# A change to a kernel

A Trainium2 kernel in raw Bass. Each change is traced through the code before it is run; then its result is given, and at the end why.

## The inputs

From the reference program:

~~~python
D_MODEL = 1024
BATCH = 1
SEQ = 256
DEPTH = 2
CHUNK = 64
N_META = 16
SB_HEADS = 8
SB_HEAD_DIM = 64
SB_WIDTH = SB_HEADS * SB_HEAD_DIM
CONV_CH = D_MODEL // 2
CONV_K = 31
D_FF = 2816
Q_BLOCK = 128
NORM_EPS = 1e-6
LN_EPS = 1e-5
IN_SIZES = [SB_WIDTH, SB_WIDTH, SB_WIDTH, CONV_CH, CONV_CH, D_MODEL, D_MODEL]
IN_SPLITS = [int(s) for s in np.cumsum(IN_SIZES)[:-1]]
IN_WIDTH = int(sum(IN_SIZES))
N_MIXERS = 4
RMS_EPS = 1e-6
D_FF_2 = ((8 * D_MODEL // 3 + 255) // 256) * 256
DA_HEAD_DIM = 64
DA_HEADS = D_MODEL // (2 * DA_HEAD_DIM)
DA_QBLOCK = 128
RT_HEADS = 4
RT_KEY_DIM = D_MODEL // RT_HEADS
RT_VAL_DIM = 2 * RT_KEY_DIM
RT_CHUNK = 128
SG_WIDTH = 3 * D_MODEL
SG_GROUPS = 8
SG_CHUNK = 128
LRU_WIDTH = ((4 * D_MODEL // 3 + 255) // 256) * 256
LRU_BLOCK = 128
LRU_BLOCKS = LRU_WIDTH // LRU_BLOCK
CONV_WIDTH = 4
RG_C = 8.0
_drawn_inputs = setup_inputs
def setup_inputs(seed=0):
    out = dict(first_inputs(seed))
    for name, value in second_inputs(seed + 1).items():
        if name != "x":
            out[name + "_2"] = value
    return out
def setup_inputs(seed=0):
    import zlib
    import numpy as np
    out = dict(_drawn_inputs(seed))
    spreads = {}
    factors = {'ffn1_norm_2': 3.791,
     'ffn2_norm_2': 5.923,
     'da_q_gain_2': 4.668,
     'da_k_gain_2': 5.247,
     'da_subln_2': 10.688,
     'rt_subln_2': 58.0}
    for name, (base, spread) in spreads.items():
        noise = np.random.default_rng([zlib.crc32(name.encode()), seed]).standard_normal(out[name].shape)
        drawn = base * np.exp(spread * noise) if base else spread * noise
        out[name] = __import__('jax').numpy.asarray(drawn.astype(out[name].dtype))
    for name, factor in factors.items():
        out[name] = (out[name] * factor).astype(out[name].dtype)
    return out
~~~

## The kernel

This version passes the check below. Parts that the changes do not touch are left out, as marked.

~~~python
import math
from contextlib import ExitStack
import numpy as np
import concourse.bass as bass
from concourse import mybir
D = 1024
KD = D // 128
META = 16
SEQ = 256
T = META + SEQ
FF = 2816
FT = FF // 128
# ... lines 13 to 15 left out
RING = 4
# ... lines 17 to 26 left out
PHASES = ["ffn", "mix", "ffn", "ffn", "mix", "ffn", "final", "ffn", "da", "ffn", "ffn", "rt", "ffn"]
FINAL = PHASES.index("final")
LAST_MIX = FINAL - 2
STREAM = {
    "ffn": [(2 * FT, K8), (2 * KD, K11)],
    "mix": [(36, K8), (8, K8), (8, K8)],
    "da": [(24, K8), (8, K8)],
# ... lines 34 to 36 left out
ACCS = {"ffn": 2 * FT, "mix": 36 + 16, "da": 16, "rt": 32, "final": 0}
def bases():
    out, p, p8, p11, a, f = [], 0, 0, 0, 0, 0
    for kind in PHASES:
        out.append(dict(P=p, P8=p8, P11=p11, A=a, F=f))
        for count, cols in STREAM[kind]:
            p += count
            if cols == K8:
                p8 += count
            else:
                p11 += count
# ... lines 48 to 51 left out
COLS = [c for kind in PHASES for count, c in STREAM[kind] for _ in range(count)]
# ... lines 53 to 55 left out
def norm_count(y):
    return y if y <= FINAL else y - 1
# ... lines 58 to 69 left out
A_SLOT, B_SLOT, V_SLOT, Q_SLOT, K_SLOT, G_SLOT = 12, 16, 8, 0, 4, 20
# ... lines 71 to 91 left out
def build(nc, w8, w11, xT, small, cst, lam, outT):
# ... lines 93 to 98 left out
    with ctx:
        def sb(name, shape, dt=f32, where=None):
            return (where or ctx).enter_context(nc.sbuf_tensor(name, shape, dt))
        def sem(name):
            return ctx.enter_context(nc.semaphore(name))
# ... lines 104 to 110 left out
        ssq = sb("ssq", [128, T])
# ... lines 112 to 120 left out
        gain = sb("gain", [128, len(PHASES), KD])
# ... lines 122 to 133 left out
        with ExitStack() as area:
# ... lines 135 to 144 left out
            gsq = sb("gsq", [128, 2, T], f32, area)
            gssq = sb("gssq", [128, T], f32, area)
        with ExitStack() as area:
            proj = sb("proj", [128, 36, T], f32, area)
            cpad = sb("cpad", [128, CH, CPAD + T], f32, area)
            qk = sb("qk", [128, 16, T], f32r, area)
            v_hi = sb("v_hi", [128, 3, 512], f32r, area)
            v_lo = sb("v_lo", [128, 3, 512], f32r, area)
            ez = sb("ez", [128, SW], f32, area)
            nlk = sb("nlk", [128, SW], f32, area)
            ex = sb("ex", [128, SW], f32, area)
            lk_hi = sb("lk_hi", [128, 2, SW], f32r, area)
            lk_lo = sb("lk_lo", [128, SW], f32r, area)
            at_hi = sb("at_hi", [128, 2, SW], f32r, area)
            at_lo = sb("at_lo", [128, 2, SW], f32r, area)
            ao_hi = sb("ao_hi", [128, 4, T], f32r, area)
            ao_lo = sb("ao_lo", [128, 4, T], f32r, area)
            tprod = sb("tprod", [128, TAP_RING, T], f32, area)
            mask_r = sb("mask_r", [128, 2 * MASKED], f32r, area)
        with ExitStack() as area:
            dist = sb("dist", [128, 384], f32, area)
            dist_r = sb("dist_r", [128, 384], f32r, area)
            slope_r = sb("slope_r", [128, DA_HEADS, 128], f32r, area)
            dqk = sb("dqk", [128, 2, 2, SEQ], f32, area)
            dsq = sb("dsq", [128, 2, SEQ], f32, area)
            drq = sb("drq", [128, 2, SEQ], f32, area)
            dn = sb("dn", [128, 2, SEQ], f32, area)
            dn_hi = sb("dn_hi", [128, 2, SEQ], f32r, area)
            dn_lo = sb("dn_lo", [128, 2, SEQ], f32r, area)
            dR = sb("dR", [128, 4], f32, area)
            dv_hi = sb("dv_hi", [128, 2, 512], f32r, area)
            dv_lo = sb("dv_lo", [128, 2, 512], f32r, area)
            dw_hi = sb("dw_hi", [128, OWN, K8], f32r, area)
            dw_lo = sb("dw_lo", [128, OWN, K8], f32r, area)
            dp = sb("dp", [128, 2, 384], f32, area)
            dst = sb("dst", [128, 16], f32, area)
            dt1 = sb("dt1", [128, 384], f32, area)
            da_ = sb("da_", [128, 384], f32, area)
            dT_hi = sb("dT_hi", [128, 2, 384], f32r, area)
            dT_lo = sb("dT_lo", [128, 2, 384], f32r, area)
            do_ = sb("do_", [128, 2, SEQ], f32, area)
            dosq = sb("dosq", [128, 2, SEQ], f32, area)
            dro = sb("dro", [128, 2, SEQ], f32, area)
            don = sb("don", [128, 2, SEQ], f32, area)
            dy_hi = sb("dy_hi", [128, DA_HEADS, SEQ], f32r, area)
            dy_lo = sb("dy_lo", [128, DA_HEADS, SEQ], f32r, area)
        with ExitStack() as area:
            rdist = sb("rdist", [128, 384], f32, area)
            rqk = sb("rqk", [128, 2, 4, SEQ], f32, area)
            rqk_hi = sb("rqk_hi", [128, 2, 4, SEQ], f32r, area)
            rqk_lo = sb("rqk_lo", [128, 2, 4, SEQ], f32r, area)
            rR = sb("rR", [128, 4], f32, area)
            rv_hi = sb("rv_hi", [128, 2, 512], f32r, area)
            rv_lo = sb("rv_lo", [128, 2, 512], f32r, area)
            rdec = sb("rdec", [128, 384], f32, area)
            rat = sb("rat", [128, 384], f32, area)
            rat_hi = sb("rat_hi", [128, 384], f32r, area)
            rat_lo = sb("rat_lo", [128, 384], f32r, area)
            ro = sb("ro", [128, 16, SEQ], f32, area)
            rosq = sb("rosq", [128, 4, SEQ], f32, area)
            rosum = sb("rosum", [128, 3, SEQ], f32, area)
            rro = sb("rro", [128, SEQ], f32, area)
            rg = sb("rg", [128, 2, SEQ], f32, area)
            rsg = sb("rsg", [128, 2, SEQ], f32, area)
            rp = sb("rp", [128, 2, SEQ], f32, area)
            ry = sb("ry", [128, 2, 16, SEQ], f32r, area)
            ry_hi, ry_lo = ry[:, 0, :, :], ry[:, 1, :, :]
        bank = [ctx.enter_context(nc.psum_tensor(f"bank{i}", [128, 512], f32)) for i in range(6)]
        pair67 = ctx.enter_context(nc.psum_tensor("bank67", [128, 2, 512], f32))
        bank += [pair67[:, 0, :], pair67[:, 1, :]]
        NORM = bank[7]
        raw_loaded = [sem(f"raw_loaded{i}") for i in range(RING)]
        hi_ready, lo_ready, panel_used = sem("hi_ready"), sem("lo_ready"), sem("panel_used")
        a_evac = sem("a_evac")
        second_half, ffn_gate_done, out_step = sem("second_half"), sem("ffn_gate_done"), sem("out_step")
        h_done, u_hi_ready, u_ready = sem("h_done"), sem("u_hi_ready"), sem("u_ready")
        sq_done, ssq_done = sem("sq_done"), sem("ssq_done")
        norm_full, log_done, R_ready, eps_set = (sem(s) for s in ("norm_full", "log_done", "R_ready", "eps_set"))
        gains_joined, R_joined = sem("gains_joined"), sem("R_joined")
        gsq_done, gssq_done, R_sq_ready, R2_mean, R2_log, R2_ready = (
            sem(s) for s in ("gsq_done", "gssq_done", "R_sq_ready", "R2_mean", "R2_log", "R2_ready"))
        silu_done, prod_done = sem("silu_done"), sem("prod_done")
        hid_hi_ready, hid_ready = sem("hid_hi_ready"), sem("hid_ready")
        gain_loaded, mean_loaded, const_loaded, const_r = (
# ... lines 229 to 234 stand in the diff
        ysum_step, mu_full, yc_done, ysq_done = (sem(s) for s in ("ysum_step", "mu_full", "yc_done", "ysq_done"))
        var_full, r2_done, yn_done, ysilu = (sem(s) for s in ("var_full", "r2_done", "yn_done", "ysilu"))
        ysq_sum = sem("ysq_sum")
        co_hi_ready, co_ready, m_done = (sem(s) for s in ("co_hi_ready", "co_ready", "m_done"))
        m_hi_ready, m_ready, gate_done = (sem(s) for s in ("m_hi_ready", "m_ready", "gate_done"))
        r2_log, d_ro_log, d_rq_log, r_ro_log = (
            sem(s) for s in ("r2_log", "d_ro_log", "d_rq_log", "r_ro_log"))
        qk_hi_ready, qk_ready, vt_full, v_hi_ready, v_ready = (
            sem(s) for s in ("qk_hi_ready", "qk_ready", "vt_full", "v_hi_ready", "v_ready"))
        z_full, az_done, e_done, l_done, nlk_done = (
            sem(s) for s in ("z_full", "az_done", "e_done", "l_done", "nlk_done"))
        lk_hi_ready, lk_ready, c_full = (sem(s) for s in ("lk_hi_ready", "lk_ready", "c_full"))
        at_hi_ready, at_ready = (sem(s) for s in ("at_hi_ready", "at_ready"))
        o_full, ao_hi_ready, ao_ready = (sem(s) for s in ("o_full", "ao_hi_ready", "ao_ready"))
        d_sq_done, d_qksum, d_rq_done, d_n_done, d_n_hi, d_n_ready = (
            sem(s) for s in ("d_sq_done", "d_qksum", "d_rq_done", "d_n_done", "d_n_hi", "d_n_ready"))
        d_v_hi, d_v_ready, d_s_full, d_bias_ready = (
            sem(s) for s in ("d_v_hi", "d_v_ready", "d_s_full", "d_bias_ready"))
        d_R_full, d_R_log, d_R_ready = (sem(s) for s in ("d_R_full", "d_R_log", "d_R_ready"))
        d_nmax, d_exps, d_rec, d_c1, d_t1, d_a_done = (
            sem(s) for s in ("d_nmax", "d_exps", "d_rec", "d_c1", "d_t1", "d_a_done"))
        d_t_full, d_T_hi, d_T_ready, d_av_full, d_o_done, d_osq = (
            sem(s) for s in ("d_t_full", "d_T_hi", "d_T_ready", "d_av_full", "d_o_done", "d_osq"))
        d_osum, d_ro_done, d_on_done, d_y_hi, d_y_ready = (
            sem(s) for s in ("d_osum", "d_ro_done", "d_on_done", "d_y_hi", "d_y_ready"))
        r_vt_full, r_v_hi, r_v_ready, r_qk_hi, r_qk_ready, r_s_full = (
            sem(s) for s in ("r_vt_full", "r_v_hi", "r_v_ready", "r_qk_hi", "r_qk_ready", "r_s_full"))
        r_dec, r_at_done, r_at_hi, r_at_ready, r_av_full, r_o_done = (
            sem(s) for s in ("r_dec", "r_at_done", "r_at_hi", "r_at_ready", "r_av_full", "r_o_done"))
        r_osq, r_osum, r_ro_done, r_on_done = (sem(s) for s in ("r_osq", "r_osum", "r_ro_done", "r_on_done"))
        r_R_full, r_R_log, r_R_ready, r_osq_step = (
            sem(s) for s in ("r_R_full", "r_R_log", "r_R_ready", "r_osq_step"))
        r_silu, r_p_done, r_y_hi, r_y_ready = (sem(s) for s in ("r_silu", "r_p_done", "r_y_hi", "r_y_ready"))
        block = ctx.enter_context(nc.Block())
        def win(y):
            return slice(first_col(y), T)
        def width(y):
            return T - first_col(y)
        def products(pe, out, slot, k, x_hi, x_lo, first, last):
            w_h, w_l = whi[:, slot, k * 128:k * 128 + 128], wlo[:, slot, k * 128:k * 128 + 128]
            pe.matmul(out, w_h, x_hi, start=first, stop=False)
            pe.matmul(out, w_h, x_lo, start=False, stop=False)
            return pe.matmul(out, w_l, x_hi, start=False, stop=last)
        def joined_products(pe, out, slot, k, both, first, last):
            w_h, w_l = whi[:, slot, k * 128:k * 128 + 128], wlo[:, slot, k * 128:k * 128 + 128]
            pe.matmul(out[:, :], w_h, both, start=first, stop=False, skip_group_check=True)
            return pe.matmul(out[:, 0:SEQ], w_l, both[:, 0, :], start=False, stop=last, skip_group_check=True)
        def act_split(act, n, it=0):
            if not isinstance(it, int) or n < PANELS:
                act.wait_ge(raw_loaded[n % RING], 16 * (n // RING + 1) + 16 * it)
                if n >= RING:
                    act.wait_ge(panel_used, n - RING + 1 + RING * it)
                act.activation(whi[:, n % RING, 0:COLS[n]], raw[:, n % RING, 0:COLS[n]],
                               ACT.Copy).then_inc(hi_ready, 1)
        def dve_split(dve, n, it=0):
            if not isinstance(it, int) or n < PANELS:
                dve.wait_ge(hi_ready, n + 1 + RING * it)
                dve.tensor_tensor(wlo[:, n % RING, 0:COLS[n]], raw[:, n % RING, 0:COLS[n]],
# ... lines 293 to 298 stand in the diff
            if y == FINAL + 1 or y == len(PHASES):
                return
            if y == FINAL and f == 0:
                act.wait_ge(gains_joined, 1)
            if y == 0:
                act.wait_ge(x_loaded[f // X_TILES], 16)
            else:
                act.wait_ge(h_done, KD * y + f + 1)
            act.activation(u_hi[:, f, win(y)], h[:, f, win(y)], ACT.Copy,
                           scale=norm_gain(y, f)).then_inc(u_hi_ready, 1)
            if y == FINAL:
                if f >= 2:
                    act.wait_ge(gssq_done, f - 1)
                act.activation(gsq[:, f % 2, win(y)], h[:, f, win(y)], ACT.Square,
                               scale=gain[:, y, f:f + 1]).then_inc(gsq_done, 1)
        def dve_update(dve, y, f):
            if y == FINAL + 1 or y == len(PHASES):
                return
            dve.wait_ge(u_hi_ready, u_base(y) + f + 1)
# ... lines 318 to 323 stand in the diff
            n = norm_count(y)
# ... lines 325 to 330 stand in the diff
                if f == 0:
                    pool.wait_ge(norm_full, n)
                    pool.tensor_tensor(ssq[:, win(y)], h[:, f, win(y)], h[:, f, win(y)],
                                       ALU.mult).then_inc(ssq_done, 1)
                else:
                    pool.wait_ge(ssq_done, KD * n + f)
                    pool.tensor_tensor(sq[:, win(y)], h[:, f, win(y)], h[:, f, win(y)],
                                       ALU.mult).then_inc(sq_done, 1)
# ... lines 339 to 345 stand in the diff
                        pool.tensor_tensor(gssq[:, win(y)], (gsq[:, 0, :] if f == 1 else gssq)[:, win(y)],
                                           gsq[:, f % 2, win(y)], ALU.add).then_inc(gssq_done, 1)
        def out_sum(hd):
            return bank[3][:, SEQ:2 * SEQ] if hd < 4 else bank[4 if hd % 2 == 0 else 2][:, 0:SEQ]
        def rt_acc(t, c):
            return 4 * t + c if t < RT_HEADS else 4 * RT_HEADS + 8 * (t - RT_HEADS) + c
        def norm_step(t):
            return 0 if t <= RT_HEADS else 1
        def panel_bank(j):
            return j % (2 if j < FOUR_BANKS else 4)
        def pe_norm(pe, y):
            if y == 0:
                pe.wait_ge(mean_loaded, 16)
            pe.wait_ge(ssq_done, KD * (norm_count(y) + 1))
            if y == FINAL:
                pe.wait_ge(gssq_done, KD - 1)
                pe.matmul(NORM[:, 0:SEQ], mean_d, ssq[:, win(y)], start=True, stop=True)
                pe.matmul(NORM[:, SEQ:2 * SEQ], mean_d, gssq[:, win(y)], start=True, stop=True).then_inc(norm_full, 1)
                return
            pe.matmul(NORM[:, 0:width(y)], mean_d, ssq[:, win(y)],
                      start=True, stop=True).then_inc(norm_full, 1)
        def act_norm(act, y):
            n = norm_count(y) + 1
            if y > 0:
                act.preload_act_table_set(LN_EXP)
            act.wait_ge(norm_full, n)
            if y == FINAL:
                act.activation(L1[:, win(y)], NORM[:, 0:SEQ], ACT.Ln, bias=rms_eps).then_inc(log_done, 1)
                act.wait_ge(log_done, n)
                act.activation(R_sq[:, win(y)], L1[:, win(y)], ACT.Exp, scale=-1.0).then_inc(R_sq_ready, 1)
                act.activation(R2[:, win(y)], L1[:, win(y)], ACT.Exp, scale=-0.5).then_inc(R_ready, 1)
                act.wait_ge(R2_mean, 1)
                act_rsqrt(act, R_sq[:, win(y)], R_sq[:, win(y)], rms_eps, R2_log, 1, R2_ready)
                return
            act_rsqrt(act, R[:, win(y)], NORM[:, 0:width(y)], rms_eps, log_done, n, R_ready)
        def joined_before(y):
            ffns = sum(1 for z in range(y) if PHASES[z] == "ffn" and width(z) == SEQ)
            return ffns, (2 * KD - 1) * ffns + (KD - 1) * PHASES[:y].count("rt")
        def act_rsqrt(act, out, src, eps, log_done, count, done):
            act.activation(out, src, ACT.Ln, bias=eps).then_inc(log_done, 1)
            act.wait_ge(log_done, count)
            act.activation(out, out, ACT.Exp, scale=-0.5).then_inc(done, 1)
        products_at = [i for i, (_, k) in enumerate(POOL_ORDER) if k > 0]
        @block.sync
        def _(sp):
            sp.dma_start(raw[:, 0, 0:K8], w8[0, :, :]).then_inc(raw_loaded[0], 16)
            for i in range(X_PARTS):
                sp.dma_start(h[:, X_TILES * i:X_TILES * (i + 1), :],
                             xT[:, X_TILES * T * i:X_TILES * T * (i + 1)].rearrange("p (f t) -> p f t", t=T))\
                  .then_inc(x_loaded[i], 16)
            def panels(n0, count, src, d0, cols):
                def group(it, empty=False):
                    for j in range(1 if empty else 0, RING):
                        n = n0 + j
                        if not empty:
                            sp.wait_ge(lo_ready, n - RING + 1 + RING * it)
                        sp.dma_start(raw[:, n % RING, 0:cols], src[d0 + j + RING * it, :, :])\
                          .then_inc(raw_loaded[n % RING], 16)
                first = 1 if n0 == 0 else 0
                if first:
                    group(0, empty=True)
                with sp.Fori(first, count // RING) as it:
                    group(it)
            for y, kind in enumerate(PHASES):
                b = BASE[y]
                n, d8 = b["P"], b["P8"]
                for count, cols in STREAM[kind]:
                    if cols == K8:
                        panels(n, count, w8, d8, cols)
                        d8 += count
                    else:
                        panels(n, count, w11, b["P11"], cols)
                    n += count
            for f in range(KD):
                sp.wait_ge(h_done, KD * len(PHASES) + f + 1)
                sp.dma_start(outT[f * 128:f * 128 + 128, :], h[:, f, META:T]).then_inc(stored, 16)
            sp.wait_ge(stored, 16 * KD)
        @block.tensor
        def _(pe):
            def ffn(y):
                b, N, W = BASE[y], width(y), win(y)
                slow = y == 0
                def gate_up(it, norm=False):
                    for j in range(RING):
# ... lines 430 to 444 left out
                        if norm and y == FINAL + 1 and j == 0:
                            pe_norm(pe, FINAL)
# ... lines 447 to 453 left out
            def out_proj(y, n0, per_tile, tiles, x, ready, count, N, lag=3):
                group, joined = RING // per_tile, N == SEQ
                def tile(j, it, both):
                    pe.wait_ge(h_done, KD * (y + 1) + j - 1 + group * it)
                    for q in range(per_tile):
                        n = n0 + per_tile * j + q
                        pe.wait_ge(lo_ready, n + 1 + RING * it)
                        for k in range(tiles):
                            K, last = q * tiles + k, per_tile * tiles - 1
                            if j == 0 and (K == 0 or K > last - lag):
                                pe.wait_ge(ready, count - (lag if K == 0 else last - K))
# ... lines 465 to 476 left out
            def mix(y, l):
                b = BASE[y]
                P, A = b["P"], b["A"]
                W2, N2 = win(y + 1), width(y + 1)
# ... lines 481 to 598 left out
                pe.wait_ge(h_done, KD * (y + 1))
# ... lines 600 to 609 left out
                for f in range(2, KD):
# ... lines 611 to 613 left out
                    else:
                        pe.wait_ge(h_done, KD * (y + 1) + (f - 3 if f < 6 else f - 1))
# ... lines 616 to 627 left out
            def da(y):
# ... lines 629 to 646 left out
                def qk_sums(hd):
                    pe.wait_ge(d_sq_done, 2 * (hd + 1))
                    pe.matmul(bank[4][:, :], mean_64, dsq[:, :, :].rearrange("p a t -> p (a t)"),
# ... lines 650 to 714 left out
                for t in range(DA_HEADS):
# ... lines 716 to 727 left out
                    if t == 0:
                        for i in range(2):
                            mm = pe.matmul(bank[6][:, 2 * i:2 * i + 2], ssq[:, META + 128 * i:META + 128 * i + 128],
# ... lines 731 to 773 left out
            def rt(y):
# ... lines 775 to 791 left out
                for t in range(RT_HEADS + 2):
                    for c in range(8):
# ... lines 794 to 799 left out
                        if t == 0 and c == 1:
                            for i in range(2):
                                mm = pe.matmul(bank[6][:, 2 * i:2 * i + 2], ssq[:, META + 128 * i:META + 128 * i + 128],
# ... lines 803 to 845 left out
            for y, kind in enumerate(PHASES):
# ... lines 847 to 851 left out
                elif kind == "da":
                    da(y)
# ... lines 854 to 856 left out
        def _(act):
# ... lines 858 to 867 left out
            for f in range(KD):
                act.activation(x_square(f), h[:, f, :], ACT.Square).then_inc(x_sq_done, 1)
# ... lines 870 to 884 left out
            def ffn(y):
                b, W = BASE[y], win(y)
                if y != FINAL + 1:
# ... lines 888 to 934 left out
            def mix(y, l):
                b = BASE[y]
                P, A, H = b["P"], b["A"], SB_HEADS * l
                W2, N2 = win(y + 1), width(y + 1)
# ... lines 939 to 941 left out
                def tap_products(count):
                    for m in range(state["tap"], min(state["tap"] + count, len(products_at))):
# ... lines 944 to 961 left out
                def gate_sigmoid(i):
                    g0, count = (G_SLOT + KD + 2 * i, 22 + 2 * i) if i < 4 else (G_SLOT + 2 * i - KD, 22 + 2 * i)
                    act.wait_ge(a_evac, A + count)
# ... lines 965 to 1009 left out
                for p in range(PAIRS):
# ... lines 1011 to 1023 left out
                    if p == PAIRS - 1:
                        for c in range(CH):
                            act.wait_ge(yc_done, CH * l + c + 1)
                            act.activation(cpad[:, c, CPAD:CPAD + N2], proj[:, A_SLOT + c, W2], ACT.Square)\
# ... lines 1028 to 1062 left out
            def da(y):
# ... lines 1064 to 1077 left out
                def qk_factor(hd):
                    act.wait_ge(d_qksum, hd + 1)
                    act_rsqrt(act, drq[:, :, :].rearrange("p a t -> p (a t)"), bank[4][:, :], rms_eps,
# ... lines 1081 to 1085 left out
                    act.wait_ge(d_nmax, 2 * (hd + 1))
                    for i, (c0, w) in enumerate(((0, 128), (128, 256))):
                        for m in range(2):
                            j = 2 * i + m
                            act.activation(dp[:, m, c0:c0 + w], bank[6 + m][:, c0:c0 + w], ACT.Exp,
                                           bias=dst[:, 4 + j:5 + j], accum_out=dst[:, 8 + j:9 + j])\
                               .then_inc(d_exps, 1)
                def qk_high(hd):
                    act.wait_ge(d_n_done, 2 * (hd + 1))
                    if hd >= 1:
                        act.wait_ge(d_s_full, hd)
                    act.activation(dn_hi[:, :, :], dn[:, :, :], ACT.Copy).then_inc(d_n_hi, 1)
                def qk_squares(hd):
                    act.wait_ge(a_evac, A + 2 * hd + 2)
                    for i in range(2):
                        act.activation(dsq[:, i, :], dqk[:, hd % 2, i, :], ACT.Square).then_inc(d_sq_done, 1)
                def out_squares(hd):
                    act.wait_ge(d_o_done, hd + 1)
                    if hd >= 2:
                        act.wait_ge(d_osum, hd - 1)
                    act.activation(dosq[:, hd % 2, :], do_[:, hd % 2, :], ACT.Square).then_inc(d_osq, 1)
                def split(part, hd):
                    act_split(act, P + DA_PANELS.index((part, hd)) + RING)
                for t in range(DA_HEADS):
                    if t == 4:
                        act.wait_ge(d_R_ready, 1)
                    if t >= 4 and t % 2 == 0:
                        v_high(t // 2 - 2)
                    split(0, t)
                    if t == 1:
                        act.wait_ge(d_R_full, 1)
                        act_rsqrt(act, dR[:, :], bank[6][:, 0:4], rms_eps, d_R_log, 1, d_R_ready)
                    if t >= 5:
                        out_factor(t - 5)
                    if t >= 2:
                        exps(t - 2)
                    if t >= 3:
                        weights_high(t - 3)
                    if t >= 1:
                        qk_factor(t - 1)
                    split(1, t)
                    qk_squares(t)
                    if t >= 1:
                        qk_high(t - 1)
                    if t >= 4:
                        out_squares(t - 4)
                    if t >= 5:
                        normed_hi(t - 5)
                    if V_LAG <= t < DA_HEADS - 1:
                        split(2, t - V_LAG)
                def own_panel(i):
                    n = P + 28 + i
                    act.wait_ge(raw_loaded[n % RING], 16 * (n // RING + 1))
                    act.activation(dw_hi[:, i, :], raw[:, n % RING, 0:K8], ACT.Copy).then_inc(hi_ready, 1)
                v_high(2)
                out_factor(3)
                qk_factor(7)
                weights_high(5)
                normed_hi(3)
                qk_high(7)
                exps(6)
                split(2, 5)
                split(2, 6)
                out_squares(4)
                v_high(3)
                weights_high(6)
                exps(7)
                out_squares(5)
                out_factor(4)
                split(2, 7)
                normed_hi(4)
                out_factor(5)
                weights_high(7)
                out_squares(6)
                own_panel(0)
                out_factor(6)
                out_squares(7)
                normed_hi(5)
                normed_hi(6)
                own_panel(1)
# ... lines 1166 to 1176 stand in the diff
                P, A = b["P"], b["A"]
                act_norm(act, y)
                def gated_hi(j):
                    act.wait_ge(r_p_done, j + 1)
                    act.activation(ry_hi[:, j, :], rp[:, j % 2, :], ACT.Copy).then_inc(r_y_hi, 1)
                for t in range(RT_HEADS + 2):
                    for c in range(8):
                        j = 8 * (t - RT_HEADS) + c
                        if 2 <= t and c == norm_step(t):
                            act.wait_ge(r_osum, t - 1)
                            act_rsqrt(act, rro[:, :], bank[7][:, 0:SEQ], rms_eps, r_ro_log, t - 1, r_ro_done)
                        if 1 <= t <= RT_HEADS and c == 0:
                            hd = t - 1
                            if hd == 0:
                                act.wait_ge(table_loaded, 16 * 2)
                            else:
                                act.wait_ge(r_at_done, hd)
                            act.activation(rdec[:, :], rdist[:, :], ACT.Exp,
                                           scale=math.log(1.0 - 2.0 ** (-5 - hd))).then_inc(r_dec, 1)
                        act_split(act, P + 8 * t + c + RING)
                        if t == 0 and c == 2:
                            act.wait_ge(r_R_full, 1)
                            act_rsqrt(act, rR[:, :], bank[6][:, 0:4], rms_eps, r_R_log, 1, r_R_ready)
                        if t >= RT_HEADS:
                            act.wait_ge(a_evac, A + rt_acc(t, c) + 1)
                            act.activation(rsg[:, c % 2, :], rg[:, c % 2, :], ACT.Silu).then_inc(r_silu, 1)
                        if j >= 1:
                            gated_hi(j - 1)
                        if t < RT_HEADS and c == 3:
                            act.wait_ge(a_evac, A + rt_acc(t, c) + 1)
                            act.activation(rqk_hi[:, t % 2, :, :], rqk[:, t % 2, :, :], ACT.Copy).then_inc(r_qk_hi, 1)
                        if not 1 <= t <= RT_HEADS:
                            continue
                        hd = t - 1
                        if c == 0:
                            if hd == 0:
                                act.wait_ge(r_R_ready, 1)
                            act.wait_ge(r_vt_full, hd + 1)
                            act.activation(rv_hi[:, 0, :], bank[2][:, :], ACT.Copy, scale=rR[:, 0:1]).then_inc(r_v_hi, 1)
                            act.wait_ge(panel_used, P + 8 * t)
                            act.activation(rv_hi[:, 1, :], bank[3][:, :], ACT.Copy, scale=rR[:, 2:3]).then_inc(r_v_hi, 1)
                        if c == 1:
                            act.wait_ge(r_at_done, hd + 1)
                            act.activation(rat_hi[:, :], rat[:, :], ACT.Copy).then_inc(r_at_hi, 1)
                        if c == 4:
                            act.wait_ge(r_o_done, 2 * (hd + 1))
                            if hd >= 1:
                                act.wait_ge(r_osq_step, 2 * hd)
                            act.activation(rosq[:, :, :], ro[:, 4 * hd:4 * hd + 4, :], ACT.Square).then_inc(r_osq, 1)
                gated_hi(15)
                out_proj(y, P + 48, 2)
            layer = 0
            for y, kind in enumerate(PHASES):
                if kind == "ffn":
                    ffn(y)
                elif kind == "mix":
                    mix(y, layer)
                    layer += 1
                elif kind == "final":
                    act_norm(act, y)
                    act.wait_ge(lam_step, 2)
                    act.activation(lam2[:, 0:2], lam2[:, 0:2], ACT.Exp).then_inc(lam_exp, 1)
                elif kind == "da":
                    da(y)
                else:
                    rt(y)
        @block.vector
        def _(dve):
            for tile, value in ((rms_eps, RMS_EPS), (ln_eps, LN_EPS), (one, 1.0)):
                dve.memset(tile, value).then_inc(eps_set, 1)
            dve.memset(lam2[:, :], 0.0).then_inc(h_done, KD)
            dve_split(dve, 0)
            for f in range(KD):
                dve_update(dve, 0, f)
            for n in range(1, RING):
                dve_split(dve, n)
            dve.wait_ge(x_sq_done, KD)
            dve.tensor_tensor(sl[:, :, :], sl[:, :, :], pr[:, :, :], ALU.add).then_inc(x_sum, 1)
            dve.wait_ge(x_sum, 2)
            dve.tensor_tensor(sl[:, :, :], sl[:, :, :], gt[:, :, :], ALU.add).then_inc(x_sum, 1)
            dve.wait_ge(x_sum, 3)
            dve.tensor_tensor(ssq[:, :], sl[:, 0, :], sl[:, 1, :], ALU.add).then_inc(ssq_done, KD)
            dve_split(dve, RING)
            dve.tensor_tensor(both_gains[:, :], gain[:, FINAL, :], gain[:, FINAL + 1, :], ALU.mult).then_inc(gains_joined, 1)
            dve_split(dve, RING + 1)
            def out_proj(y, n0, per_tile, factor, N, sources=None, done=None, split_ahead=0):
                W = win(y if N == width(y) else y + 1)
                ahead = joined_before(y)[1]
                for f in range(KD):
                    src = sources[f] if sources else bank[4 + f % 2][:, 0:N]
                    dve.wait_ge(panel_used, n0 + (done[f] if done else per_tile * (f + 1)))
                    if PHASES[y] == "ffn" and N == SEQ:
                        o = gt[:, f % 2, W]
                        if f < KD - 1:
                            dve.tensor_reduce(o, bank[4 + f % 2][:, :].rearrange("p (a t) -> p t a", t=SEQ), AX.X, ALU.add)\
# ... lines 1272 to 1276 left out
                        dve.tensor_tensor(h[:, f, W], h[:, f, W], o, ALU.add).then_inc(h_done, 1)
                    elif PHASES[y] == "rt" and f < KD - 1:
                        dve.tensor_tensor(h[:, f, W], bank[4 + f % 2][:, SEQ:2 * SEQ], h[:, f, W], ALU.add)\
                           .then_inc(out_step, 1)
                        dve.wait_ge(out_step, ahead + f + 1)
                        dve.tensor_tensor(h[:, f, W], src, h[:, f, W], ALU.add).then_inc(h_done, 1)
                    else:
                        dve.scalar_tensor_tensor(out=h[:, f, W], in0=src, scalar=factor,
                                                 in1=h[:, f, W], op0=ALU.mult, op1=ALU.add).then_inc(h_done, 1)
# ... lines 1286 to 1294 left out
            def final_factor(y):
                W = win(y)
# ... lines 1297 to 1305 left out
            def ffn(y):
                b, N, W = BASE[y], width(y), win(y)
                tiles0 = FT * joined_before(y)[0]
                def joined_tile(n, g, F, f, p, it, it4, it2):
                    at = tiles0 + F - b["F"]
                    dve.wait_ge(second_half, 2 * at + 1 + it4)
                    dve.tensor_tensor(gt[:, p, W], bank[g % 4][:, 0:SEQ], half[:, 0, :], ALU.add).then_inc(a_evac, 1)
# ... lines 1313 to 1316 left out
                    dve.tensor_tensor(up[:, p, W], bank[(g + 1) % 4][:, 0:SEQ], half[:, 1, :], ALU.add).then_inc(a_evac, 1)
# ... lines 1318 to 1343 left out
                if y == FINAL + 1:
                    final_factor(y)
                    for it in range(2):
                        for p in range(2):
                            tile(b["P"] + 2 * p, b["A"] + 2 * p, b["F"] + p, 2 * it + p, p, it, False)
                            for f in (4 * it + 2 * p, 4 * it + 2 * p + 1):
                                dve.scalar_tensor_tensor(out=h[:, f, W], in0=h[:, f, W], scalar=gain[:, FINAL, f:f + 1],
                                                         in1=R2[:, W], op0=ALU.mult, op1=ALU.mult).then_inc(h_done, 1)
# ... lines 1352 to 1356 left out
                with dve.Fori(2 if y == FINAL + 1 else (1 if y == 0 else 0), FT // 2 - 1) as it:
# ... lines 1358 to 1363 left out
            def mix(y, l):
                b = BASE[y]
                P, A, H = b["P"], b["A"], SB_HEADS * l
                W2, N2 = win(y + 1), width(y + 1)
# ... lines 1368 to 1378 left out
                def taps(count):
                    total, f0 = len(DVE_ORDER), T - N2
                    for i in range(state["tap"], min(state["tap"] + count, total)):
                        c, k = DVE_ORDER[i]
                        acc = bank[TAP_BANK + c][:, 0:N2]
                        if k == 0:
                            dve.wait_ge(cin_done, CH * l + CONV_ORDER.index(c) + 1)
                            dve.tensor_scalar(acc, cpad[:, c, f0:T], conv_w(l, c, 0),
                                              conv_w(l, c, CONV_K), ALU.mult, ALU.add).then_inc(tap_done, 1)
                        else:
                            dve.wait_ge(tap_done, total * l + DVE_ORDER.index((c, k - 1)) + 1)
                            dve.scalar_tensor_tensor(out=acc if k < CONV_K - 1 else cacc[:, c, W2],
                                                     in0=cpad[:, c, f0 + k:k + T], scalar=conv_w(l, c, k), in1=acc,
                                                     op0=ALU.mult, op1=ALU.add).then_inc(tap_done, 1)
# ... lines 1393 to 1425 left out
                def terms(hd):
# ... lines 1427 to 1429 left out
                    dve.scalar_tensor_tensor(out=nlk[:, :], in0=bank[6 + hd % 2][:, 0:SW], scalar=0.0, in1=ez[:, :],
                                             op0=ALU.max, op1=ALU.add).then_inc(nlk_done, 1)
# ... lines 1432 to 1495 left out
                for p in range(4):
# ... lines 1497 to 1501 left out
                    for f in (2 * p, 2 * p + 1):
                        m = proj[:, G_SLOT + f, W2]
                        dve.wait_ge(a_evac, A + 44 + f + 1)
                        dve.tensor_tensor(m, m, proj[:, G_SLOT + KD + f, W2], ALU.add).then_inc(m_done, 1)
# ... lines 1506 to 1513 left out
            def da(y):
                b = BASE[y]
                P, A, W = b["P"], b["A"], win(y)
                dve.wait_ge(lam_step, 5)
                dve.wait_ge(R_ready, norm_count(y) + 1)
                def evac(part, hd):
                    dve.wait_ge(panel_used, P + DA_PANELS.index((part, hd)) + 1)
                    dve.tensor_tensor(dqk[:, hd % 2, part, :], bank[part][:, 0:SEQ], R[:, W], ALU.mult).then_inc(a_evac, 1)
# ... lines 1522 to 1544 left out
                def qk_normed(hd):
# ... lines 1546 to 1548 left out
                    for i, g in enumerate((q_gain, k_gain)):
                        dve.scalar_tensor_tensor(out=dn[:, i, :], in0=dqk[:, hd % 2, i, :], scalar=g,
                                                 in1=drq[:, i, :], op0=ALU.mult,
# ... lines 1552 to 1555 left out
                def weights(hd):
# ... lines 1557 to 1567 left out
                    for i, (c0, w) in enumerate(((0, 128), (128, 256))):
                        dve.wait_ge(d_t1, 2 * hd + i + 1)
                        dve.scalar_tensor_tensor(out=da_[:, c0:c0 + w], in0=dp[:, 0, c0:c0 + w],
                                                 scalar=dst[:, 12 + 2 * i:13 + 2 * i], in1=dt1[:, c0:c0 + w],
                                                 op0=ALU.mult, op1=ALU.add).then_inc(d_a_done, 1)
# ... lines 1573 to 1611 left out
                def out_tile(f):
# ... lines 1613 to 1615 left out
                    dve.tensor_tensor(h[:, f, W], src, h[:, f, W], ALU.add).then_inc(h_done, 1)
# ... lines 1617 to 1658 left out
            def rt(y):
                b = BASE[y]
                P, A, W = b["P"], b["A"], win(y)
# ... lines 1662 to 1725 left out
            for y, kind in enumerate(PHASES):
# ... lines 1727 to 1731 left out
                elif kind == "final":
# ... lines 1733 to 1735 left out
                    dve.tensor_reduce(lam2[:, 0:2], lam_p[:, :, :], AX.X, ALU.add).then_inc(lam_step, 1)
                    dve.tensor_scalar(sub_gain, sub_raw, 1.0 - LAM_INIT, None, ALU.mult).then_inc(lam_step, 1)
                    dve.tensor_scalar(q_gain, q_raw, 64 ** -0.5, None, ALU.mult).then_inc(lam_step, 1)
                elif kind == "da":
                    da(y)
# ... lines 1741 to 1743 left out
        def _(pool):
# ... lines 1745 to 1750 left out
            for y, kind in enumerate(PHASES):
                if kind in ("da", "rt"):
                    pool.wait_ge(panel_used, BASE[y]["P"])
                    at = {"da": CONSTS * 128, "rt": CONSTS * 128 + 384}[kind]
                    dst = {"da": dist, "rt": rdist}[kind]
                    pool.dma_start(dst[:, :], cst[:, at:at + 384]).then_inc(table_loaded, 16)
                if kind == "da":
# ... lines 1758 to 1762 left out
                if kind == "mix":
                    l, W2 = layer, win(y + 1)
# ... lines 1765 to 1768 left out
                    for i, (c, k) in enumerate(POOL_ORDER):
                        acc = proj[:, A_SLOT + c, W2]
                        if k == 0:
                            pool.wait_ge(cin_done, CH * l + CONV_ORDER.index(c) + 1)
                            pool.tensor_scalar(acc, cpad[:, c, T - width(y + 1):T], conv_w(l, c, 0),
                                               conv_w(l, c, CONV_K), ALU.mult, ALU.add).then_inc(pool_tap_done, 1)
                        else:
# ... lines 1776 to 1778 left out
                            pool.tensor_tensor(acc, acc, tprod[:, m % TAP_RING, W2], ALU.add)\
# ... lines 1780 to 1782 left out
                    for c in range(1, CH):
                        if c > 1:
                            pool.wait_ge(ysum_step, 3 * l + c - 1)
                        pool.tensor_tensor(sq[:, W2], sq[:, W2] if c > 1 else proj[:, A_SLOT, W2],
                                           proj[:, A_SLOT + c, W2], ALU.add).then_inc(ysum_step, 1)
                    N2 = width(y + 1)
                    for c in range(1, CH):
# ... lines 1790 to 1792 left out
                        pool.tensor_tensor(cpad[:, 0, CPAD:CPAD + N2], cpad[:, 0, CPAD:CPAD + N2],
                                           cpad[:, c, CPAD:CPAD + N2], ALU.add).then_inc(ysq_sum, 1)
                if kind == "rt":
                    for hd in range(RT_HEADS):
                        pool.wait_ge(r_osq, hd + 1)
                        pool.tensor_tensor(rosum[:, 0:2, :], rosq[:, 0:2, :], rosq[:, 2:4, :], ALU.add)\
# ... lines 1799 to 1802 left out
                        pool.tensor_tensor(rosum[:, 2, :], rosum[:, 0, :], rosum[:, 1, :], ALU.add)\
                            .then_inc(r_osq_step, 1)
                if y + 1 < len(PHASES):
                    pool_update(pool, y + 1)
GAINS = len(PHASES) * KD
# ... lines 1808 to 1889 left out
~~~

## The check

Each version is built for the chip and then run in the instruction-level simulator with its race detector on. The run must end, and the outputs must be finite and agree with the reference within bounds. A version can fail by a data race, a semaphore race, a deadlock, NaN or inf, wrong values, a read of memory that it has not written, or a refusal by the build. The simulator fills memory that was never written with NaN and refuses most reads of bytes that still belong to an earlier tile.

## Change 1, to the kernel above

~~~diff
--- before.py
+++ after.py
@@ -229,6 +229,7 @@
             sem(s) for s in ("gain_loaded", "mean_loaded", "const_loaded", "const_r"))
         x_loaded = [sem(f"x_loaded{i}") for i in range(X_PARTS)]
         x_sq_done, x_sum = sem("x_sq_done"), sem("x_sum")
+        da_sq_done = sem("da_sq_done")
         lam_step, lam_exp, table_loaded, stored = (sem(s) for s in ("lam_step", "lam_exp", "table_loaded", "stored"))
         pad_done, b_gate, cin_done, tap_done, tap_product, pool_tap_done = (
             sem(s) for s in ("pad_done", "b_gate", "cin_done", "tap_done", "tap_product", "pool_tap_done"))
@@ -293,6 +294,8 @@
                                   whi[:, n % RING, 0:COLS[n]], ALU.subtract).then_inc(lo_ready, 1)
         def x_square(f):
             return (gt, up, sl, pr)[f // 2][:, f % 2, :]
+        def da_square(f):
+            return dqk[:, f // 2, f % 2, :] if f < 4 else (dsq if f < 6 else drq)[:, f % 2, :]
         def norm_gain(y, f):
             return both_gains[:, f:f + 1] if y == FINAL else gain[:, y, f:f + 1]
         def act_update(act, y, f):
@@ -318,6 +321,10 @@
             dve.scalar_tensor_tensor(out=u_lo[:, f, win(y)], in0=h[:, f, win(y)],
                                      scalar=norm_gain(y, f), in1=u_hi[:, f, win(y)],
                                      op0=ALU.mult, op1=ALU.subtract).then_inc(u_ready, 1)
+            if y == FINAL and f == KD - 1:
+                dve.wait_ge(gsq_done, KD)
+                dve.wait_ge(gssq_done, KD - 2)
+                dve.tensor_tensor(gssq[:, win(y)], gssq[:, win(y)], gsq[:, f % 2, win(y)], ALU.add).then_inc(gssq_done, 1)
         def pool_update(pool, y):
             if y == FINAL + 1:
                 return
@@ -325,6 +332,15 @@
             if y == 0:
                 pool.wait_ge(x_sq_done, 4)
                 pool.tensor_tensor(gt[:, :, :], gt[:, :, :], up[:, :, :], ALU.add).then_inc(x_sum, 1)
+                return
+            if PHASES[y - 1] == "da":
+                pool.wait_ge(norm_full, n)
+                for f in range(1, KD):
+                    pool.wait_ge(da_sq_done, f + 1)
+                    if f > 1:
+                        pool.wait_ge(ssq_done, KD * n + f)
+                    pool.tensor_tensor(ssq[:, win(y)], da_square(0) if f == 1 else ssq[:, win(y)], da_square(f),
+                                       ALU.add).then_inc(ssq_done, 2 if f == 1 else 1)
                 return
             for f in range(KD):
                 pool.wait_ge(h_done, KD * y + f + 1)
@@ -339,7 +355,7 @@
                     pool.wait_ge(sq_done, (KD - 1) * (n - 1) + f)
                     pool.tensor_tensor(ssq[:, win(y)], ssq[:, win(y)], sq[:, win(y)],
                                        ALU.add).then_inc(ssq_done, 1)
-                    if y == FINAL:
+                    if y == FINAL and f < KD - 1:
                         pool.wait_ge(gsq_done, f + 1)
                         if f > 1:
                             pool.wait_ge(gssq_done, f - 1)
@@ -1166,11 +1182,20 @@
                 out_factor(7)
                 own_panel(2)
                 normed_hi(7)
+                def square(f):
+                    act.wait_ge(h_done, KD * (y + 1) + f + 1)
+                    act.activation(da_square(f), h[:, f, win(y)], ACT.Square).then_inc(da_sq_done, 1)
                 for f in range(RING):
                     act_update(act, y + 1, f)
+                for f in range(RING):
+                    square(f)
                 act_split(act, P + 24 + RING + OWN)
                 for f in range(RING, KD):
+                    if f == KD - 1:
+                        square(f)
                     act_update(act, y + 1, f)
+                    if f < KD - 1:
+                        square(f)
                     act_split(act, P + 24 + f + RING)
             def rt(y):
                 b = BASE[y]
~~~

### Trace

1. Hunks in order.
   - 229: a new semaphore, `da_sq_done`.
   - 293: `da_square(f)` maps f 0..3 to `dqk`, 4..5 to `dsq` and 6..7 to `drq`.
   - 318: `dve_update` at y == FINAL, f == 7 adds the last `gssq` sum on Vector.
   - 325: `pool_update` gains a `return` for y == 0 and a new branch for `PHASES[y - 1] == "da"`, which sums the squares into `ssq` and touches `norm_full`, `da_sq_done` and `ssq_done`.
   - 339: the Pool `gssq` add is limited to f < KD - 1.
   - 1166: in `da`, ACT computes `square(f)` between its updates and splits.

2. Constants. `PHASES` has index 6 "final", 8 "da" and 11 "rt". KD is 8, and `norm_count(y)` is y up to 6 and y - 1 after. The Pool loop calls `pool_update(pool, y + 1)` for y + 1 = 1..12. The call for y = 7 returns at once. The new branch fires only for y = 9, where n = 8.

3. Shapes and legality. At y = 9 `win(y)` is taken as 256 columns, since `dve.tensor_tensor(dqk[...], bank[part][:, 0:SEQ], R[:, W], ...)` multiplies SEQ columns by `R[:, W]` in da. The f32 tensors `dqk` [128,2,2,256], `dsq` and `drq` [128,2,256] yield [128,256] slices. `da_square(0)` is dqk[:,0,0], (3) is dqk[:,1,1], (5) is dsq[:,1] and (7) is drq[:,1]; all are in range. The Pool operands are all in SBUF, as the PSUM page of the Trainium skill demands.

4. The FINAL hunk. Is `gssq_done` still enough for PE? Pool now increments at f = 1..6, reaching 6. Vector waits `gssq_done` for KD - 2 = 6 and `gsq_done` for 8, adds `gsq[:, 1]`, and brings it to 7. PE waits `gssq_done` for KD - 1 = 7. ACT writes gsq at f = 7 after `gssq_done` 6, by which point Pool's f = 5 read of slot 1 has ended. Vector's read and rewrite of `gssq` follows Pool's sixth increment. Two engines raise this semaphore, but the second does so only after its own wait for all of the first's increments. Could Vector block the chain? ACT's f = 7 needs `h_done`, which Vector has already raised, and Pool's sums need `sq_done` from Pool itself and `norm_full` 6, raised by an earlier `pe_norm`. This hunk closes.

5. ACT order in da. `square(f)` waits `h_done` for 8*9 + f + 1. `act_update(act, 9, f)` waits for the same value. The four squares follow four updates that have already met those counts. At f = 7 the square comes first with the same count as the update. Thus no new `h_done` wait precedes a split more strictly than before, and no cycle arises there.

6. Overwriting `dqk`, `dsq` and `drq`: are earlier readers finished? `h_done` for tile 0 of this phase comes from Vector's `out_tile`, which rests on the heads' products. Head 7's `drq` reader is Vector's `qk_normed`, which ACT's `qk_high(7)` awaited through `d_n_done` 16. The `dsq` reader is PE's `qk_sums(7)`, which ACT awaited through `d_qksum` 8 in `qk_factor(7)`. The `dqk` readers at head 7 are covered by `d_n_done` too. These close.

7. What of the later life of those bytes? The area is shared with the ffn area holding `gsq` and with rt's area. The declarations at lines 135 to 144 are left out, so whether a buffer that ffn 9 writes early lies under `dqk` while Pool is still adding cannot be settled here.

8. Pool's new sum, n = 8. f = 1: wait `norm_full` 8, `da_sq_done` 2, add, `ssq_done` +2. If earlier phases give 8 each, the count goes from 64 to 66. f = 2 waits 8*8 + 2 = 66 and raises it to 67. f = 7 waits 71 and raises it to 72. PE's norm of y = 9 waits KD*(8 + 1) = 72. `da_sq_done` is raised by ACT alone, 1 to 8, with waits 2..8. `norm_full` 8 orders the overwrite of `ssq` after PE's last norm. `ssq_done` stays consistent.

9. What did the replaced path increment besides `ssq_done`? The ordinary loop has, for each f of 1..7, `pool.tensor_tensor(sq[:, win(y)], ...).then_inc(sq_done, 1)`, then `pool.wait_ge(sq_done, (KD - 1) * (n - 1) + f)`. The new branch returns before that loop and never raises `sq_done`. Does a later count depend on those seven increments?

10. Run the count of `sq_done`. Calls y = 1..6 (n = 1..6) give 42. y = 7 gives none. y = 8 (n = 7) waits 7*6 + f = 43..49 and reaches 49, which matches. y = 9 now gives none, so 49 stays. y = 10: `PHASES[9]` is "ffn", so the ordinary loop runs with n = 9. f = 0: `norm_full` 9, `ssq_done` goes from 72 to 73. f = 1: `ssq_done` 73 is met and the mult raises `sq_done` to 50. Next, `pool.wait_ge(sq_done, (KD - 1) * (n - 1) + f)` asks for 7*8 + 1 = 57.

11. Could anything else supply the missing seven? The diff's context line at 339 keeps the formula unchanged and `n = norm_count(y)` is also unchanged. In the printed code the only increment of `sq_done` is the mult in this same loop, on Pool. Pool is the engine that waits, and its next mult stands behind the wait in its own stream. The value rests at 50 against 57 on every schedule.

12. Consequence. Pool stops in `pool_update(10)`, so `ssq_done` stays at 73 while PE's norm for y = 10 waits KD*(9 + 1) = 80. `norm_full` for that phase is never raised, ACT's `act_norm` waits for ever, and the outputs are never stored.

13. Weighing. The FINAL rearrangement and ACT's squares close by their counts. The overlay in step 7 is an open possibility that rests on lines not shown. The seven absent `sq_done` increments are certain and stop Pool one phase after da whatever the timing. The forecast is a hang at the `sq_done` wait for 57.

Verdict before the run: it deadlocks (chance of passing: 3 in 100).

### Result

The version deadlocked.

~~~text
DeadlockException: Deadlock detected!
simulate(): machine quiescent with 13 timeline(s) still parked — deadlock:
  Core 0: PL waits for an instruction of its own.
  The program has branches, so an instruction said to be still to come may never run.
  Core 0: PL is stuck at I-17915 (TensorTensor, kernel.py:356): sq_done (Sem114) is 50 and must be >= 57. PL I-17918 (TensorTensor, kernel.py:353) would add 1, but comes 2 instructions after this wait, on the same engine; 19 more instructions would add to it.
  Core 0: ACT is stuck at I-12881 (Activation, kernel.py:401): norm_full (Sem116) is 9 and must be >= 10. PE I-8186 (Matmult, kernel.py:381) would add 1, but PE is stuck at it; 2 more instructions would add to it.
  Core 0: DVE is stuck at I-16368 (RegisterMove, just before kernel.py:1337): R_ready (Sem118) is 9 and must be >= 10. ACT I-12883 (Activation, kernel.py:403) would add 1, but comes 1 instruction after I-12881, where ACT is stuck; 2 more instructions would add to it.
  Core 0: SP is stuck
~~~

## Trying a fix

Steps 9 to 12 found this fault: Pool's `sq_done` is 50 against 57, ACT's `norm_full` 9 against 10, Vector's `R_ready` 9 against 10. The repair must drop the seven absent increments from every later wait, at y = 10, 11 and 12, by counting the "da" phases already passed.

~~~diff
--- before.py
+++ after.py
@@ -353,5 +353,5 @@
                     pool.tensor_tensor(sq[:, win(y)], h[:, f, win(y)], h[:, f, win(y)],
                                        ALU.mult).then_inc(sq_done, 1)
-                    pool.wait_ge(sq_done, (KD - 1) * (n - 1) + f)
+                    pool.wait_ge(sq_done, (KD - 1) * (n - 1 - PHASES[:y - 1].count("da")) + f)
                     pool.tensor_tensor(ssq[:, win(y)], ssq[:, win(y)], sq[:, win(y)],
                                        ALU.add).then_inc(ssq_done, 1)
~~~

The slice `PHASES[:y - 1]` holds no "da" up to y = 8 and one from y = 10, so the waits there become 50 to 56, then 57 to 63 and 64 to 70, exactly what the mults supply. `ssq_done` needs no change, since the new branch adds eight. No memory is added. What remains is a race or overlay behind left-out lines in the last phases; ffn 9 was already passed by Pool, PE and ACT, which makes that unlikely. Chance of passing: 89 in 100.

The patched version passed the check.

The run confirms the shifted counts and bears out the forecast: the patched version passed, though it was not run on a chip. The patch cures the fault. Lowering the waits was not the only possible repair, as "must" before the run suggests: the new branch could have supplied the seven increments instead. Each corrected wait again counts the mult just before it, so no order is added and no part of the change or overlap is given up. The squares on ACT, the split `gssq` sum and the reuse of `dqk` passed only together; no run tested one alone.

## Why change 1 failed

A semaphore wait for an absolute count is met only if the increments made by then add up to what its formula counts, whichever phase makes them. The rule comes from the code: `(KD - 1) * (n - 1) + f` takes n from `norm_count(y)`, which leaves out only the call for FINAL + 1. Before the change, y = 9 ran the ordinary loop and supplied its seven. By the code, a chip would hang too, since the missing increments exist on no schedule.

The trace in hindsight. The forecast of the trace was right, by the right cause. Steps 9 to 11 decided it, and their counts hold, as do those of step 12. Step 1 misreads the diff in saying that `pool_update` gains a `return` for y == 0: that branch already ended in the `return` which the diff prints as context and which now ends the new branch, so the path for y == 0 is unchanged. Step 8 is thin: `norm_full` 8 does not cover PE's other `ssq` read in da, the `bank[6]` matmul. That is likely covered because ACT waits `d_R_full` before its squares; the increment is left out. Step 6 rested partly on left-out products, and step 7 left the overlay of `dqk` with ffn storage open. The patched version differs from the failing one only in the wait, so its pass shows that the check found no fault in that overlay or in the FINAL sum; it settles nothing about the chip.

To carry over. When a phase is given a path that returns before a shared loop, list every semaphore that loop raises and recompute the cumulative waits on it in every later phase that still uses it.
